# A change to a kernel

A Trainium2 kernel in raw Bass. Each change is traced through the code before it is run; then its result is given, and at the end why.

## The inputs

From the reference program:

~~~python
D_MODEL = 1024
BATCH = 1
SEQ = 512
DEPTH = 2
GRID_W = 64
CTX_LEN = 256
HEAD_DIM = 64
N_Q_HEADS = 8
N_KV_HEADS = 2
Q_GROUP = N_Q_HEADS // N_KV_HEADS
ATTN_W = N_Q_HEADS * HEAD_DIM
KV_W = N_KV_HEADS * HEAD_DIM
POOL_WINDOWS = (2, 4, 8, 16)
N_POOL_GROUPS = len(POOL_WINDOWS)
POOL_W = D_MODEL // 2
POOL_GROUP_W = POOL_W // N_POOL_GROUPS
CONV_W = D_MODEL // 2
CONV_K = 31
N_BRANCHES = 3
Q_END = ATTN_W
K_END = Q_END + KV_W
V_END = K_END + KV_W
P_END = V_END + POOL_W
C_END = P_END + 2 * CONV_W
IN_W = C_END + N_BRANCHES * D_MODEL
D_FF = -(-8 * D_MODEL // (3 * 256)) * 256
Q_BLOCK = 128
ROPE_THETA = 10000.0
EPS = 1e-6
kernel_name = 'hybrid_gqa_pool_conformer_prefix_dit'
_drawn_inputs = setup_inputs
def setup_inputs(seed: int = 0) -> dict:
    key = jax.random.key(seed)
    ks = jax.random.split(key, 32)
    f32 = jnp.float32
    D = D_MODEL
    def nrm(k, shape, scale):
        return jax.random.normal(k, shape, f32) * scale
    return {
        'x': nrm(ks[0], (BATCH, SEQ, D), 1.0),
        'c': nrm(ks[1], (BATCH, D), 1.0),
        'ctx': nrm(ks[2], (BATCH, CTX_LEN, D), 1.0),
        'c_ctx': nrm(ks[3], (D,), 1.0),
        'w_ada': nrm(ks[4], (DEPTH, D, 6 * D), 0.5 * D ** -0.5),
        'b_ada': nrm(ks[5], (DEPTH, 6 * D), 0.01),
        'g_pre1': 1.0 + nrm(ks[6], (DEPTH, D), 0.05),
        'g_post1': 1.0 + nrm(ks[7], (DEPTH, D), 0.05),
        'g_pre2': 1.0 + nrm(ks[8], (DEPTH, D), 0.05),
        'g_post2': 1.0 + nrm(ks[9], (DEPTH, D), 0.05),
        'w_in': nrm(ks[10], (DEPTH, D, IN_W), D ** -0.5),
        'q_norm': 1.0 + nrm(ks[11], (DEPTH, HEAD_DIM), 0.05),
        'k_norm': 1.0 + nrm(ks[12], (DEPTH, HEAD_DIM), 0.05),
        'w_attn_o': nrm(ks[13], (DEPTH, ATTN_W, D), ATTN_W ** -0.5),
        'pool_w': nrm(ks[14], (DEPTH, N_POOL_GROUPS, POOL_GROUP_W, POOL_GROUP_W), POOL_GROUP_W ** -0.5),
        'pool_scale': 1.0 + nrm(ks[15], (DEPTH, POOL_W), 0.05),
        'w_pool_o': nrm(ks[16], (DEPTH, POOL_W, D), POOL_W ** -0.5),
        'conv_dw': nrm(ks[17], (DEPTH, CONV_K, CONV_W), CONV_K ** -0.5),
        'conv_b': nrm(ks[18], (DEPTH, CONV_W), 0.01),
        'conv_ln_g': 1.0 + nrm(ks[19], (DEPTH, CONV_W), 0.05),
        'conv_ln_b': nrm(ks[20], (DEPTH, CONV_W), 0.01),
        'w_conv_o': nrm(ks[21], (DEPTH, CONV_W, D), CONV_W ** -0.5),
        'w_out': nrm(ks[22], (DEPTH, D, D), D ** -0.5),
        'w_ffn_in': nrm(ks[23], (DEPTH, D, 2 * D_FF), D ** -0.5),
        'w_ffn_out': nrm(ks[24], (DEPTH, D_FF, D), D_FF ** -0.5),
    }
def setup_inputs(seed=0):
    import zlib
    import numpy as np
    out = dict(_drawn_inputs(seed))
    spreads = {}
    factors = {'ctx': 4.27,
     'b_ada': 2.752,
     'g_post1': 2.727,
     'g_post2': 2.798,
     'q_norm': 8.0,
     'k_norm': 8.0,
     'pool_scale': 3.311,
     'conv_b': 8.0,
     'conv_ln_g': 4.166,
     'conv_ln_b': 28.013}
    for name, (base, spread) in spreads.items():
        noise = np.random.default_rng([zlib.crc32(name.encode()), seed]).standard_normal(out[name].shape)
        drawn = base * np.exp(spread * noise) if base else spread * noise
        out[name] = __import__('jax').numpy.asarray(drawn.astype(out[name].dtype))
    for name, factor in factors.items():
        out[name] = (out[name] * factor).astype(out[name].dtype)
    return out
~~~

## The kernel

This version passes the check below. Parts that the changes do not touch are left out, as marked.

~~~python
from contextlib import ExitStack, contextmanager
import numpy as np
import concourse.bass as bass
from concourse import mybir
F32 = mybir.dt.float32
F32R = mybir.dt.float32r
ACT = mybir.ActivationFunctionType
ALU = mybir.AluOpType
AX = mybir.AxisListType
P = 128
D = 1024
KT = D // P
CTX, LAT = 256, 512
T = CTX + LAT
LAYERS = 2
HD = 64
HEADS = 8
KV = 2
EPS = 1e-6
BR = 4
TAPS = 31
HALF = TAPS // 2
WIN = (2, 4, 8, 16)
D_FF = 2816
FT = D_FF // P
GROUPS = (8, 8, 6)
RING = 4
RAW = 2
ADA = 48
S_KV, S_Q, S_CONV, S_P0, S_POOL, S_P1, S_P2, S_OUT, S_FF = 0, 4, 8, 16, 32, 40, 56, 72, 80
FF_IN, FF_OUT = [], []
# ... lines 32 to 36 left out
SLABS = _s
POOL_ORDER = (("u", 3), ("u", 2), ("w", 3), ("u", 1), ("w", 2), ("u", 0), ("w", 1), ("w", 0))
ADA_PE, ADA_START = KT, 2 * KT
ADA_SLOTS = 6
ADA_STEPS = {}
for _ly, _phase, _first, _width, _steps in (
        (0, "p1", S_P1, 2, KT), (0, "out", S_OUT, 1, KT - 2), (0, "ffo0", FF_OUT[0], 1, KT),
        (0, "ffo1", FF_OUT[1], 1, KT), (1, "p1", SLABS + S_P1, 2, KT), (1, "out", SLABS + S_OUT, 1, 2)):
    for _j in range(_steps):
        ADA_STEPS[(_ly, _phase, _j)] = (ADA_START + 2 * len(ADA_STEPS), _first + _width * _j)
assert ADA_START + 2 * len(ADA_STEPS) == LAYERS * ADA
V_BADA, V_GPRE1, V_GPOST1, V_GPRE2, V_GPOST2 = 0, 48, 56, 64, 72
V_QN, V_KN, V_PS, V_DW = 80, 81, 82, 86
V_CB = V_DW + BR * TAPS
V_LG, V_LB = V_CB + BR, V_CB + 2 * BR
NV = V_LB + BR
C_ID, C_ONE, C_BLK, C_ROT, C_EDGE, C_COS, C_SIN = 0, 128, 256, 384, 512, 576, 576 + T
NC = C_SIN + T
TT = T // P
TOK = {"post1": 0, "post2": 0, "pre1": TT, "pre2": TT, "conv": 2 * TT, "k": 3 * TT, "q": 5 * TT}
NTOK = 5 * TT + TT * HEADS
GC, GL = HALF, HALF + CTX + HALF
GW = GL + LAT + HALF
CW = GW - 2 * HALF
UC, UL = 8, 8 + CTX + 8
UW = UL + LAT + 8
def slab_blocks(s):
    if S_P0 <= s < S_POOL or S_P1 <= s < S_OUT:
        return 4 if s % 2 else 8
    if S_POOL <= s < S_P1:
        return 1 if POOL_ORDER[s - S_POOL][0] == "w" else 8
    for g, n in enumerate(GROUPS):
        if FF_OUT[g] <= s < FF_OUT[g] + KT:
            return n
    return 8
def build(nc, io, known):
    noted, strides = {}, {}
    old_marks, old_strides = known
    class Tally:
        def __init__(self, name):
            self.name, self.sem, self.n = name, ctx.enter_context(nc.semaphore(name)), 0
            self.start, self.key, self.i = None, None, None
            tallies[name] = self
        def up(self, *name):
            self.n += 1
            if name:
                assert name not in noted, name
                noted[name] = (self.name, self.n, self.key)
            return self.sem, 1
        def ago(self, back=0):
            v = self.n - back
            if self.key is None:
                return self.sem, max(v, 1)
            return self.sem, self.i * old_strides.get((self.key, self.name), 0) + max(v, 1)
    tallies = {}
    def seen(*name, i=None, back=0):
        if name not in old_marks:
            assert not old_marks, name
            return tallies["rounded"].sem, 1
        tally, value, key = old_marks[name]
        if key is None or i is None:
            assert key is None or back == 0, name
            return tallies[tally].sem, value
        stride = old_strides[(key, tally)]
        return tallies[tally].sem, i * stride + (value - back * stride)
# ... lines 102 to 117 left out
    with ctx:
        def sb(name, shape, dt=F32):
            return ctx.enter_context(nc.sbuf_tensor(name, [P] + shape, dt))
        def overlay(name, size, *layouts):
            out = []
            for layout in layouts:
                with ExitStack() as open_:
                    for n, shape, dt in layout:
                        out.append(open_.enter_context(nc.sbuf_tensor(n, [P] + shape, dt)))
            sb(name, [size // 4])
            return out
# ... lines 129 to 155 left out
        raw = sb("w_raw", [RAW, KT * P])
# ... lines 157 to 159 left out
        const = sb("const", [NC])
        vec = sb("vec", [LAYERS, NV])
        cvec, silu_c = sb("cvec", [KT, 2]), sb("silu_c", [KT, 2])
        c_row = sb("c_row", [2, D])
        mod = sb("mod", [LAYERS, ADA, 2])
        gain = sb("gain", [LAYERS, 4, KT, 2])
        ust = sb("unit_stats", [4, 8])
        token_rs = sb("token_rs", [NTOK])
        ps = ctx.enter_context(nc.psum_tensor("ps", [P, 8, 512], F32))
        psf = ps[:].rearrange("p b n -> p (b n)")
        A = [psf[:, 0:1024], psf[:, 1024:2048]]
        B = psf[:, 2048:3072]
        O = psf[:, 3072:3584]
        DD = psf[:, 3584:4096]
        OD = psf[:, 3072:4096]
        def token_sum(kind, c, n):
            c += 2048 if kind in ("post1", "post2", "conv") else 3072
            return psf[:, c:c + n]
# ... lines 178 to 180 left out
        def sem(name):
            return ctx.enter_context(nc.semaphore(name))
# ... lines 183 to 190 left out
        ada_dot = Tally("ada_dot")
        pe_done = Tally("pe_done")
        act_tmp = Tally("act_tmp")
        act_hi = Tally("act_hi")
        act_out = Tally("act_out")
        dve_tmp = Tally("dve_tmp")
        dve_lo = Tally("dve_lo")
        dve_out = Tally("dve_out")
        pool_norm = Tally("pool_norm")
        dve_tap = Tally("dve_tap")
        def lo_of(ly):
            return 0 if ly == 0 else CTX
        def chunks(lo):
            return ([(0, CTX, 1)] if lo == 0 else []) + [(CTX, T, 0)]
        def at(w, c0, c1):
            return w[:, 256 + c0:256 + c1]
        def units(ly):
            out, b = [], 0
            for h in range(HEADS):
                for q0, nq, nk in ([(CTX, 4, T)] + ([(0, 2, CTX)] if ly == 0 else [])):
                    out += [(h, q0, nk, q, nq, b) for q in range(nq)]
                    b += 1
            return out
        def first_tile(n):
            return n // 2 + ADA_PE * (n % 2)
        def value_steps(us):
            todo, out = [], {}
            for u in range(2, len(us) + 2):
                if us[u - 2][3] == us[u - 2][4] - 1:
                    parts = 1 if us[u - 2][2] == CTX else 3
                    todo += [(u - 2, part, parts) for part in range(parts)]
                n = 1 if u < len(us) + 1 else len(todo)
                out[u], todo = todo[:n], todo[n:]
            return out
        def q_scale(unit):
            h, q0, nk, q, nq, b = unit
            c = TOK["q"] + (q0 // P + q) * HEADS + h
            return token_rs[:, c:c + 1]
        pool_adds, pool_lows = (1, 4), (1, 3, 5)
        def square(k):
            return ns[:, (0, 1, 4, 5)[k % 4]]
        def norm_tile(n):
            return ns[:, (2, 3, 6)[n % 3]]
        block = ctx.enter_context(nc.Block())
        @block.sync
        def _(sp):
            eng_name[id(sp)] = "sp"
            total = LAYERS * SLABS
            def load(s, blocks, i=None):
                if s >= RAW or i is not None:
                    sp.wait_ge(split, s - RAW + 1 if i is None else i * RING + (s - RAW + 1))
                src = io["w"][s] if i is None else io["w"][bass.ds(i * RING + s, 1)].rearrange(
                    "a p n -> (a p) n")
                sp.dma_start(raw[:, s % RAW, 0:blocks * P], src[:, 0:blocks * P]).then_inc(
                    w_loaded[s % RAW], 16)
            def load_ada(k):
                if k >= ADA_START + 2:
                    sp.wait_ge(*seen("ada", k - 2))
                sp.dma_start(ada_raw[:, k % 2, :], io["ada"][k // ADA, k % ADA]).then_inc(ada_loaded[k % 2], 16)
            def load_run(a, b):
                s = a
                while s < b:
                    pat = [slab_blocks((s + k) % SLABS) for k in range(RING)]
                    n = 0
                    while s % RING == 0 and s + RING * (n + 1) <= b and pat == [
                            slab_blocks((s + RING * n + k) % SLABS) for k in range(RING)]:
                        n += 1
                    if n >= 2 and s >= RAW:
                        with sp.Fori(0, n) as i:
                            for k in range(RING):
                                load(s + k, pat[k], i)
                        s += RING * n
                    else:
                        load(s, pat[0])
                        s += 1
            sp.dma_start(c_row[:], io["c_row"]).then_inc(c_row_loaded, 16)
            for n in range(ADA_START):
                if n >= ADA_SLOTS:
                    sp.wait_ge(*seen("ada", first_tile(n - ADA_SLOTS)))
                sp.dma_start(ada_first[:, n % ADA_SLOTS, :], io["ada"][0, first_tile(n)]).then_inc(
                    ada_first_loaded[n % ADA_SLOTS], 16)
            at_s = 0
            for k, slab in ADA_STEPS.values():
                stop = min(slab + RING + 1, total)
                load_run(at_s, stop)
                at_s = stop
                load_ada(k)
                load_ada(k + 1)
            load_run(at_s, total)
        @block.gpsimd
        def _(pool):
            eng_name[id(pool)] = "pool"
            def split_slab(s, i=None):
                pool.wait_ge(rounded.sem, s + 1 if i is None else i * RING + (s + 1))
                nc.gpsimd.tensor_tensor(wl[:, s % RING, :], raw[:, s % RAW, :], wh[:, s % RING, :],
                                        ALU.subtract).then_inc(split, 1)
            def split_run(a, b):
                n = (b - a) // RING
                if n:
                    with pool.Fori(0, n) as i:
                        for k in range(RING):
                            split_slab(a + k, i)
                for s in range(a + RING * n, b):
                    split_slab(s)
            def add_squares(ly, st, lo, k):
                pool.wait_ge(*seen("sq", ly, st, k))
                pool.wait_ge(*seen("sq", ly, st, k - 1))
                nc.gpsimd.tensor_tensor(square(k - 1)[:, lo:T], square(k - 1)[:, lo:T], square(k)[:, lo:T],
                                        ALU.add).then_inc(*pool_norm.up("sq2", ly, st, k - 1))
            def residual(ly, st, lo, reload, nxt=None):
                for k in range(KT):
                    if k in pool_adds:
                        if reload:
                            pool.wait_ge(x_loaded[k], reload)
                        pool.wait_ge(*seen("rt", ly, st, k))
                        nc.gpsimd.tensor_tensor(x[:, k, lo:T], x[:, k, lo:T], norm_tile(k)[:, lo:T], ALU.add).then_inc(
                            *pool_norm.up("x", ly, st, k))
                    if k % 2 and nxt:
                        add_squares(*nxt, lo, k)
            def lows(ly, st, lo):
                for k in pool_lows:
                    pool.wait_ge(*seen("hh", ly, st, k))
                    nc.gpsimd.tensor_tensor(hl[:, k, lo:T], norm_tile(k)[:, lo:T], hh[:, k, lo:T],
                                            ALU.subtract).then_inc(*pool_norm.up("hl", ly, st, k))
            for k in range(1, KT, 2):
                add_squares(0, "pre1", 0, k)
            at_s = 2
            split_run(0, at_s)
            lows(0, "pre1", 0)
            for ly in range(LAYERS):
                lo = lo_of(ly)
                stop = ly * SLABS + S_FF + RING - 1
                split_run(at_s, stop)
                residual(ly, "post1", lo, 16 * (ly + 2), (ly, "pre2"))
                lows(ly, "pre2", lo)
                at_s = min((ly + 1) * SLABS + RING - 1, LAYERS * SLABS)
                split_run(stop, at_s)
                residual(ly, "post2", lo, None, (1, "pre1") if ly == 0 else None)
                if ly == 0:
                    lows(1, "pre1", 0)
        @block.tensor
        def _(pe):
            eng_name[id(pe)] = "pe"
            last_use = {}
            def take(w, *name):
                if w in last_use:
                    pe.wait_ge(*seen("free", *last_use[w]))
                last_use[w] = name
            def gemm(out, slabs, xh, xl, cols, i=None, k_ready=None, start_k=0, n_k=None):
                kt = 0
                n_k = sum(nb for _, nb in slabs)
                for s, nb in slabs:
                    pe.wait_ge(split, s + 1 if i is None else i * RING + (s + 1))
                    for b in range(nb):
                        if k_ready is not None:
                            pe.wait_ge(*k_ready(kt))
                        for n, (w, m) in enumerate(((wh, xh), (wh, xl), (wl, xh))):
                            for c0, c1, _ in cols:
                                ins = nc.tensor.matmul(
                                    at(out, c0, c1), w[:, s % RING, b * P:(b + 1) * P], m[:, kt, c0:c1],
                                    start=(kt == 0 and n == 0), stop=(kt == n_k - 1 and n == 2))
                        kt += 1
                    ins.then_inc(used, 1)
            def gemm_pair(outs, slabs, k_ready, cols, i=None):
                n_k, kt = sum(nb for _, _, nb in slabs), 0
                for sa, sb, nb in slabs:
                    pe.wait_ge(split, sb + 1 if i is None else i * RING + (sb + 1))
                    for b in range(nb):
                        pe.wait_ge(*k_ready(kt))
                        for out, s in zip(outs, (sa, sb)):
                            for n, (w, m) in enumerate(((wh, hh), (wh, hl), (wl, hh))):
                                for c0, c1, _ in cols:
                                    ins = nc.tensor.matmul(
                                        at(out, c0, c1), w[:, s % RING, b * P:(b + 1) * P], m[:, kt, c0:c1],
                                        start=(kt == 0 and n == 0), stop=(kt == n_k - 1 and n == 2))
                            if b == nb - 1:
                                ins.then_inc(used, 1)
                        kt += 1
            def shift_tile(k):
                n = 2 * k
                pe.wait_ge(ada_first_loaded[n % ADA_SLOTS], 16 * (n // ADA_SLOTS + 1))
                for b in range(KT):
                    ins = nc.tensor.matmul(DD[:, 2 * k:2 * k + 2],
                                           ada_first[:, n % ADA_SLOTS, b * P:(b + 1) * P],
                                           silu_c[:, b, :], start=(b == 0), stop=(b == KT - 1))
                ins.then_inc(*ada_sum.up("ada", k))
            def sums(mat, src, cols, need, *name, w="B"):
                take(w, *name)
                pe.wait_ge(*seen(*need))
                for c0, c1, _ in cols:
                    ins = nc.tensor.matmul(at(B if w == "B" else OD, c0, c1), mat, src(c0, c1), start=True, stop=True)
                ins.then_inc(*pe_done.up(*name))
            def token_sums(src, lo, kind, start=True, stop=True):
                for t in range(lo // P, TT):
                    first, last = t == lo // P, t == TT - 1
                    ins = nc.tensor.matmul(token_sum(kind, TOK[kind] + t, 1), src[:, t * P:(t + 1) * P], ones[:, 0:1],
                                           start=start and first, stop=stop and last)
                return ins
            def head_sums(src, lo, col, per_tile):
                for t in range(lo // P, TT):
                    c = col + t * per_tile
                    ins = nc.tensor.matmul(token_sum("q", c, 2), src[:, t * P:(t + 1) * P],
                                           blk[:, 0:P:HD], start=True, stop=True)
                return ins
            def spread(lo, kind, *name, heads=1):
                take("B", "spread", *name)
                pe.wait_ge(*seen("rs", *name))
                rows = P // heads
                for t in range(lo // P, TT):
                    for h in range(heads):
                        c = TOK[kind] + t * heads + h
                        ins = nc.tensor.matmul(at(B, t * P, (t + 1) * P)[h * rows:(h + 1) * rows],
# ... lines 403 to 405 left out
            def square_sum(ly, st, lo, k):
                pe.wait_ge(*seen("sq2", ly, st, k))
                ins = token_sums(square(k), lo, st, start=(k == 0), stop=(k == KT - 2))
                ins.then_inc(*pe_done.up("sqsum", ly, st, k))
                noted[("stat", ly, st)] = noted[("sqsum", ly, st, k)]
            def t_cols(t):
                return lambda c0, c1: t[:, c0:c1]
# ... lines 413 to 418 left out
            pe.wait_ge(*seen("free", "ada", 0, 0))
            for ly in range(LAYERS):
                s0 = ly * SLABS
                lo = lo_of(ly)
                cols, full = chunks(lo), chunks(0)
                def pre_ready(k):
                    return seen("hl", ly, "pre1", k)
# ... lines 426 to 477 left out
                def transposes(u):
                    h, q0, nk, q, nq, b = us[u]
                    take("B", "pt", ly, u)
                    pe.wait_ge(*seen("normed", ly, u))
                    for k in range(nk // P):
                        ins = nc.tensor.transpose(at(B, k * P, (k + 1) * P), pr[:, u % 2, k * P:(k + 1) * P], ident)
                    ins.then_inc(*pe_done.up("pt", ly, u))
                def values(u, part, parts):
                    h, q0, nk, q, nq, b = us[u]
                    if b == 0 and part == 0:
                        take("OD", "pvs", ly)
                        del last_use["OD"]
                    if part == 0:
                        take("O", "pv", ly, b)
                        if b == 0:
                            pe.wait_ge(*seen("tile", ly, "v"))
                        pe.wait_ge(*seen("free", "pt", ly, u))
                    ph, pl = ((pt0h, pt0l), (pt1h, pt1l))[b % 2]
                    d0 = HD * (h // 4)
                    share = nk // P // parts
                    for k in range(part * share, (part + 1) * share):
                        for n, (v, p) in enumerate(((vh, ph), (vh, pl), (vl, ph))):
                            ins = nc.tensor.matmul(O[0:HD, 0:nq * P], v[:, k, d0:d0 + HD], p[:, k, 0:nq * P],
                                                   start=(k == 0 and n == 0), stop=(k == nk // P - 1 and n == 2))
                    if part == parts - 1:
                        ins.then_inc(*pe_done.up("pv", ly, b))
# ... lines 504 to 518 left out
                def branch(b, xh, xl, j, i=None, parity=0, ready=None):
                    s = s0 + (S_P0, S_P1, S_P2)[b] + (2 * j if i is None else 2 * parity)
                    gemm(A[0], [(s, 8)], hh, hl, cols, i)
                    if i is None:
                        take(1, "value", ly, b, j)
                    else:
                        pe.wait_ge(*seen("free", "value", ly, b, 1 - parity, i=i, back=1 - parity))
                    gemm(A[1], [(s + 1, 4)], xh, xl, cols, i, ready)
                def branch_loop(b, xh, xl, ready):
                    for w in range(2):
                        take(w, "gate" if w == 0 else "value", ly, b, 1)
                    pe.wait_ge(*ready)
                    with repeat(pe, KT // 2, ly, "branch", b) as i:
                        for c in range(2):
                            pe.wait_ge(*seen("free", "gate", ly, b, 1 - c, i=i, back=1 - c))
                            branch(b, xh, xl, None, i, c)
# ... lines 535 to 578 left out
                    def ff_in(i, ready=None):
                        if ready:
                            for name in ("ffa", "ffb"):
                                pe.wait_ge(*seen("free", name, ly, g, 1, i=i, back=1))
                            gemm_pair(A, [(s, s + 1, 8)], ready, cols, i)
                        for c in range(1 if ready else 0, 2):
                            pe.wait_ge(*seen("free", "ffa", ly, g, 1 - c, i=i, back=1 - c))
                            gemm(A[0], [(s + 2 * c, 8)], hh, hl, cols, i)
                            pe.wait_ge(*seen("free", "ffb", ly, g, 1 - c, i=i, back=1 - c))
                            gemm(A[1], [(s + 2 * c + 1, 8)], hh, hl, cols, i)
# ... lines 589 to 596 left out
                        take(j % 2, "ffo", ly, g, j)
                        gemm(A[j % 2], [(s + j, nf)], midh, midl, cols,
                             k_ready=(lambda k: seen("midl", ly, g, k % 2, i=k // 2)) if j == 0 else None)
                    for k in range(2):
                        pe.wait_ge(*seen("free", *last_use.pop(k)))
                pe.wait_ge(*seen("ysum", ly, "post2"))
                token_sums(t3, lo, "post2").then_inc(*pe_done.up("stat", ly, "post2"))
                spread(lo, "post2", ly, "post2")
        @block.scalar
        def _(act):
            eng_name[id(act)] = "act"
            nxt = [0]
            total = LAYERS * SLABS
            def round_slab(s, i=None):
                nb = slab_blocks(s % SLABS) if s >= RING else 8
                if i is None:
                    act.wait_ge(w_loaded[s % RAW], 16 * (s // RAW + 1))
                    if s >= RING:
                        act.wait_ge(used, s - RING + 1)
                else:
                    act.wait_ge(w_loaded[s % RAW], i * (16 * RING // RAW) + 16 * (s // RAW + 1))
                    act.wait_ge(used, i * RING + (s - RING + 1))
                nc.scalar.activation(wh[:, s % RING, 0:nb * P], raw[:, s % RAW, 0:nb * P],
                                     ACT.Copy).then_inc(*rounded.up())
            def rounds(s):
                while nxt[0] <= min(s, total - 1):
                    round_slab(nxt[0])
                    nxt[0] += 1
            def result_of(s, i=None):
                if i is None:
                    rounds(s + RING - 1)
                else:
                    round_slab(s + RING - 1, i)
                act.wait_ge(used, s + 1 if i is None else i * RING + (s + 1))
            def sq_in(st, lo, x_ready, store=False):
                for k in range(KT):
                    act.wait_ge(*x_ready(k))
                    if store:
                        act.dma_start(io["xs"][:, k, :], x[:, k, :]).then_inc(x_stored, 16)
                    if k >= 4:
                        act.wait_ge(*seen("sqsum", *st, k // 2 * 2 - 4))
                    nc.scalar.activation(square(k)[:, lo:T], x[:, k, lo:T],
                                         ACT.Square).then_inc(*act_tmp.up("sq", *st, k))
            def root(kind, n, *name, scale=1.0):
                act.wait_ge(*seen("var", *name))
                buf = token_rs[:, TOK[kind]:TOK[kind] + n]
                nc.scalar.activation(buf, buf, ACT.Sqrt, scale=scale).then_inc(*act_tmp.up("rs", *name))
            def h_high(ly, st, lo, shift):
                for k in range(KT):
                    act.wait_ge(*seen("t", ly, st, k))
                    t = norm_tile(k)
                    for c0, c1, s in chunks(lo):
                        ins = nc.scalar.activation(t[:, c0:c1] if k in pool_lows else hh[:, k, c0:c1], t[:, c0:c1],
                                                   ACT.Identity, bias=mod[:, ly, shift + k, s:s + 1])
                        if k in pool_lows:
                            ins.then_inc(*act_tmp.up())
                    if k in pool_lows:
                        act.wait_ge(*act_tmp.ago())
                        ins = nc.scalar.activation(hh[:, k, lo:T], t[:, lo:T], ACT.Copy)
                    ins.then_inc(*act_hi.up("hh", ly, st, k))
            act.dma_start(cvec[:], io["c"]).then_inc(const_loaded, 16)
            act.dma_start(vec[:], io["vec"]).then_inc(const_loaded, 16)
            act.dma_start(const[:], io["const"]).then_inc(const_loaded, 16)
            for k in range(KT):
                act.dma_start(x[:, k, :], io["x"][:, k, :]).then_inc(x_loaded[k], 16)
            act.wait_ge(const_loaded, 16 * 3)
            nc.scalar.activation(silu_c[:], cvec[:], ACT.Tanh, scale=0.5).then_inc(*act_tmp.up("ctanh"))
            act.wait_ge(c_row_loaded, 16)
            for n in range(2):
                nc.scalar.activation(psf[:, 1024 * n:1024 * (n + 1)], c_row[:, n, :], ACT.Tanh, scale=0.5).then_inc(
                    *act_tmp.up("c_tanh", n))
            for ly in range(LAYERS):
                s0 = ly * SLABS
                lo = lo_of(ly)
                cols, full = chunks(lo), chunks(0)
                if ly == 0:
                    sq_in((0, "pre1"), 0, lambda k: (x_loaded[k], 16))
                    rounds(1)
                root("pre1", TT, ly, "pre1")
                h_high(ly, "pre1", 0, 0)
                rounds(s0 + RING - 1)
                prev = None
                for n, name in enumerate(["k", "v", "q0", "q1", "q2", "q3"]):
                    w, l0 = A[n % 2], (0 if name in "kv" else lo)
                    result_of(s0 + (S_KV + 2, S_KV + 3, S_Q, S_Q + 1, S_Q + 2, S_Q + 3)[n])
                    if prev:
                        act.wait_ge(*seen("tile", ly, prev))
                    if name == "v":
                        nc.scalar.activation(t1[:, 0:T], at(w, 0, T), ACT.Copy).then_inc(
                            *act_out.up("free", "gemm", ly, name))
                        noted[("vcopy", ly)] = noted[("free", "gemm", ly, name)]
                        act.wait_ge(*seen("vt", ly))
                        nc.scalar.activation(vh[:].rearrange("p a b -> p (a b)"), at(B, 0, T),
                                             ACT.Copy).then_inc(*act_hi.up("vh", ly))
                    else:
                        nc.scalar.activation(t1[:, l0:T], at(w, l0, T), ACT.Square).then_inc(
                            *act_tmp.up("tsq", ly, name))
                        gcol = V_KN if name == "k" else V_QN
                        nc.scalar.activation(t2[:, l0:T], at(w, l0, T), ACT.Copy,
                                             scale=vec[:, ly, gcol:gcol + 1]).then_inc(
                            *act_out.up("free", "gemm", ly, name))
                        if name == "k":
                            root("k", 2 * TT, ly, "k")
                        act.wait_ge(*seen("roped", ly, name))
                        if name == "k":
                            for kv in range(KV):
                                for p in range(2):
                                    ins = nc.scalar.activation(kk[64 * p:64 * p + 64, 2 * kv, :],
                                                               t2[64 * kv:64 * kv + 64, 0:T], ACT.Copy)
                        else:
                            j = int(name[1])
                            for p in range(2):
                                ins = nc.scalar.activation(qs[64 * p:64 * p + 64, 2 * j + p, l0:T],
                                                           t2[64 * p:64 * p + 64, l0:T], ACT.Copy)
                        ins.then_inc(*act_hi.up("hi", ly, name))
                    prev = name
                root("q", HEADS * TT, ly, "q", scale=1.0 / HD)
                result_of(s0 + S_CONV)
                act.wait_ge(*seen("stat", ly, "q3"))
                nc.scalar.activation(t1[:, lo:T], at(A[0], lo, T), ACT.Tanh, scale=0.5).then_inc(
                    *act_out.up("free", "cgate", ly, 0))
                result_of(s0 + S_CONV + 1)
                us = units(ly)
                act.wait_ge(*seen("tile", ly, "q3"))
                if ly:
                    act.wait_ge(x_stored, 16 * KT)
                def o_out(b, h, q0, nq):
                    act.wait_ge(*seen("pv", ly, b))
                    p = 64 * (h % 2)
                    nc.scalar.activation(o_raw[p:p + 64, h // 2, q0:q0 + nq * P], O[0:HD, 0:nq * P],
                                         ACT.Copy).then_inc(*act_out.up("free", "pv", ly, b))
                plan = value_steps(us)
                for u in range(len(us) + 3):
                    if u < len(us):
                        h, q0, nk, q, nq, b = us[u]
                        act.wait_ge(*seen("negmax", ly, u))
                        if u >= 2:
                            act.wait_ge(*seen("pt", ly, u - 2))
                        nc.scalar.activation(pr[:, u % 2, 0:nk], at(A[u % 2], 0, nk), ACT.Exp,
                                             bias=ust[:, 1, u % 8:u % 8 + 1], scale=q_scale(us[u]),
                                             accum_out=ust[:, 2, u % 8:u % 8 + 1]).then_inc(
                            *act_out.up("free", "scores", ly, u))
                    if 1 <= u <= len(us):
                        h, q0, nk, q, nq, b = us[u - 1]
                        act.wait_ge(*seen("pt", ly, u - 1))
                        if q == 0 and b >= 2:
                            act.wait_ge(*seen("pv", ly, b - 2))
                        ph = (pt0h, pt1h)[b % 2]
                        nc.scalar.activation(ph[:, 0:nk // P, q * P:(q + 1) * P],
                                             at(B, 0, nk).rearrange("p (k q) -> p k q", q=P),
                                             ACT.Copy).then_inc(*act_hi.up("pth", ly, u - 1))
                    for v, part, parts in plan.get(u - 1, ()):
                        if part == parts - 1:
                            h, q0, nk, q, nq, b = us[v]
                            o_out(b, h, q0, nq)
                act.wait_ge(*act_out.ago())
                for j in range(BR):
# ... lines 754 to 799 left out
                def ln_y():
                    act.wait_ge(*seen("taps", ly))
                    for j in range(BR):
                        for c0, c1, s in cols:
                            src = 0 if s else GL - GC
                            ins = nc.scalar.activation(ct[:, j, c0:c1], cacc[:, j, src:src + c1 - c0],
                                                       ACT.Identity, scale=0.5,
                                                       bias=vec[:, ly, V_CB + j:V_CB + j + 1])
                        ins.then_inc(*act_tmp.up("cy", ly, j))
                def ln_sq():
                    for j in range(BR):
                        act.wait_ge(*seen("cc", ly, j))
                        if j >= 2:
                            act.wait_ge(*seen("cqadd", ly, j - 2))
                        nc.scalar.activation(cacc[:, 2 + j % 2, lo:T], ct[:, j, lo:T], ACT.Square).then_inc(
                            *act_tmp.up("csq", ly, j))
                def ln_act(j):
                    act.wait_ge(*seen("cn", ly, j))
                    if j >= 2:
                        act.wait_ge(*seen("cm", ly, j - 2))
                    nc.scalar.activation(ct[:, j, lo:T], ct[:, j, lo:T], ACT.Identity,
                                         scale=vec[:, ly, V_LG + j:V_LG + j + 1],
                                         bias=vec[:, ly, V_LB + j:V_LB + j + 1]).then_inc(*act_tmp.up())
                    act.wait_ge(*act_tmp.ago())
                    nc.scalar.activation(cacc[:, 2 + j % 2, lo:T], ct[:, j, lo:T], ACT.Tanh,
                                         scale=0.5).then_inc(*act_tmp.up("cth", ly, j))
                    act.wait_ge(*seen("cm", ly, j))
                    nc.scalar.activation(ych[:, j, lo:T], ct[:, j, lo:T], ACT.Copy, scale=0.5).then_inc(
                        *act_hi.up("ych", ly, j))
                for j in range(KT):
                    result_of(s0 + S_P1 + 2 * j)
                    if j >= 2:
                        act.wait_ge(*seen("free", "value", ly, 1, j - 2))
                    tt = (t1, t3)[j % 2]
                    nc.scalar.activation(tt[:, lo:T], at(A[0], lo, T), ACT.Tanh, scale=0.5).then_inc(
                        *act_out.up("free", "gate", ly, 1, j))
                    result_of(s0 + S_P1 + 2 * j + 1)
                    if j == 0:
                        ln_y()
                    elif j == 2:
                        ln_sq()
                    elif j == 3:
                        root("conv", TT, ly, "conv")
                    elif j in (5, 6):
                        ln_act(2 * (j - 5))
                        ln_act(2 * (j - 5) + 1)
                branch_loop(2)
                def y_out(j, w, scale, st):
                    if j >= 2:
                        act.wait_ge(*seen("yadd", ly, st, j - 2))
                    nc.scalar.activation((t1, t2)[j % 2][:, lo:T], at(w, lo, T), ACT.Square,
                                         scale=scale).then_inc(*act_tmp.up("ysq", ly, st, j))
                    nc.scalar.activation(acc[:, j, lo:T], at(w, lo, T), ACT.Copy, scale=scale).then_inc(
                        *act_out.up("free", "out", ly, j))
                for j in range(KT):
                    result_of(s0 + S_OUT + j)
                    if j == 0:
                        act.wait_ge(*seen("ml", ly, 1, i=KT // 2 - 1))
                    y_out(j, A[j % 2], 0.5, "post1")
                for k in range(KT):
                    act.dma_start(x[:, k, lo:T], (io["x"] if ly == 0 else io["xs"])[:, k, lo:T]).then_inc(
                        x_loaded[k], 16)
                root("post1", TT, ly, "post1")
                sq_in((ly, "pre2"), lo, lambda k: seen("x", ly, "post1", k))
                root("pre2", TT, ly, "pre2")
                h_high(ly, "pre2", lo, 3 * KT)
                for g, nf in enumerate(GROUPS):
                    s = s0 + FF_IN[g]
                    with repeat(act, nf // 2, ly, "ffin", g) as i:
                        for c in range(2):
                            f = bass.ds(i * 2 + c, 1)
                            result_of(s + 2 * c, i)
                            act.wait_ge(*seen("free", "ffa", ly, g, 1 - c, i=i, back=1 - c))
                            nc.scalar.activation(t1[:, lo:T], at(A[0], lo, T), ACT.Tanh, scale=0.5).then_inc(
                                *act_tmp.up("fth", ly, g, c))
                            round_slab(s + 2 * c + 1 + RING - 1, i)
                            act.wait_ge(*seen("free", "ffb", ly, g, c, i=i))
                            nc.scalar.activation(midh[:, f, lo:T].rearrange("p a t -> p (a t)"), t3[:, lo:T],
                                                 ACT.Copy).then_inc(*act_hi.up("midh", ly, g, c))
                    nxt[0] += RING * (nf // 2)
                    for j in range(KT):
                        result_of(s0 + FF_OUT[g] + j)
                        if g == 0:
                            nc.scalar.activation(acc[:, j, lo:T], at(A[j % 2], lo, T), ACT.Copy).then_inc(
                                *act_out.up("free", "ffo", ly, g, j))
                        elif g == 2:
                            act.wait_ge(*seen("free", "ffo", ly, g, j))
                            if j >= 2:
                                act.wait_ge(*seen("yadd", ly, "post2", j - 2))
                            nc.scalar.activation((t1, t2)[j % 2][:, lo:T], acc[:, j, lo:T], ACT.Square).then_inc(
                                *act_tmp.up("ysq", ly, "post2", j))
                root("post2", TT, ly, "post2")
                if ly == 0:
                    sq_in((1, "pre1"), 0, lambda k: seen("x", 0, "post2", k), store=True)
                else:
                    for k in range(KT):
                        act.wait_ge(*seen("x", ly, "post2", k))
                        act.dma_start(io["out"][:, k, :], x[:, k, CTX:T]).then_inc(out_stored, 16)
                    act.wait_ge(out_stored, 16 * KT)
        @block.vector
        def _(dve):
            eng_name[id(dve)] = "dve"
            v = nc.vector
            def link(ins, tally, *name):
                ins.then_inc(*tally.up(*name))
                dve.wait_ge(*tally.ago())
            def variance(kind, first, cols, n, *name):
                dve.wait_ge(*seen("stat", *name))
                c = TOK[kind] + first
                buf = token_rs[:, c:c + cols]
                link(v.tensor_scalar(buf, token_sum(kind, c, cols), 1.0 / n, EPS, ALU.mult, ALU.add), dve_tmp)
                link(v.reciprocal(buf, buf), dve_tmp, "var", *name)
            def normalise(ly, st, lo, which, shift):
                dve.wait_ge(*seen("spread", ly, st))
                def low(k):
                    dve.wait_ge(*seen("hh", ly, st, k))
                    for c0, c1, s in chunks(lo):
                        ins = v.scalar_tensor_tensor(out=hl[:, k, c0:c1], in0=norm_tile(k)[:, c0:c1],
                                                     scalar=mod[:, ly, shift + k, s:s + 1], in1=hh[:, k, c0:c1],
                                                     op0=ALU.add, op1=ALU.subtract)
                        ins.then_inc(*(dve_lo.up("hl", ly, st, k) if s == 0 else dve_lo.up()))
                for k in range(KT):
                    if k >= 3:
                        dve.wait_ge(*seen("hl", ly, st, k - 3))
                    for c0, c1, s in chunks(lo):
                        ins = v.scalar_tensor_tensor(
                            out=norm_tile(k)[:, c0:c1], in0=x[:, k, c0:c1],
                            scalar=gain[:, ly, which, k, s:s + 1], in1=at(B, c0, c1),
                            op0=ALU.mult, op1=ALU.mult)
                        ins.then_inc(*(dve_tmp.up("t", ly, st, k) if s == 0 else dve_tmp.up()))
                    if k and k - 1 not in pool_lows:
                        low(k - 1)
                noted[("free", "spread", ly, st)] = noted[("t", ly, st, KT - 1)]
                low(KT - 1)
            def residual(ly, st, lo, which, reload):
                dve.wait_ge(*seen("spread", ly, st))
                for k in range(KT):
                    if k >= 3:
                        dve.wait_ge(*seen("x", ly, st, k - 3))
                    for c0, c1, s in chunks(lo):
                        ins = v.scalar_tensor_tensor(
                            out=norm_tile(k)[:, c0:c1], in0=acc[:, k, c0:c1],
                            scalar=gain[:, ly, which, k, s:s + 1], in1=at(B, c0, c1),
                            op0=ALU.mult, op1=ALU.mult)
                        ins.then_inc(*(dve_tmp.up("rt", ly, st, k) if s == 0 else dve_tmp.up()))
                    if k not in pool_adds:
                        dve.wait_ge(*dve_tmp.ago())
                        if reload:
                            dve.wait_ge(x_loaded[k], reload)
                        v.tensor_tensor(x[:, k, lo:T], x[:, k, lo:T], norm_tile(k)[:, lo:T], ALU.add).then_inc(
                            *dve_tmp.up("x", ly, st, k))
                noted[("free", "spread", ly, st)] = noted[("rt", ly, st, KT - 1)]
            def modulation(ly, g):
                m = mod[:, ly, 8 * g:8 * g + 8, :]
                b = vec[:, ly, V_BADA + 8 * g:V_BADA + 8 * g + 8]
                first = ly == 0 and g == 0
                if first:
                    dve.wait_ge(*seen("ada", 8 * g + 7))
                src = DD[:, 0:16].rearrange("p (t s) -> p t s", s=2) if first else m
                for s in range(2):
                    ins = v.tensor_tensor(m[:, :, s], src[:, :, s], b, ALU.add)
                    ins.then_inc(*(dve_out.up("free", "ada", ly, g) if s else dve_out.up()))
                dve.wait_ge(*dve_out.ago())
                if g in (0, 3):
                    return
                which, col = {1: (0, V_GPRE1), 2: (1, V_GPOST1), 4: (2, V_GPRE2), 5: (3, V_GPOST2)}[g]
                for s in range(2):
                    gv = vec[:, ly, col:col + KT]
# ... lines 968 to 974 left out
            def ada_dots(k, tile, scratch):
                for s in range(2):
                    link(v.tensor_tensor_reduce(out=scratch, in0=tile, in1=c_row[:, s, :], scale=1.0, scalar=0.0,
                                                op0=ALU.mult, op1=ALU.add,
                                                accum_out=mod[:, k // ADA, k % ADA, s:s + 1]),
                         ada_dot, *(("ada", k) if s else ()))
            def ada_step(*step):
                if step not in ADA_STEPS:
                    return
                for k in (ADA_STEPS[step][0], ADA_STEPS[step][0] + 1):
                    dve.wait_ge(ada_loaded[k % 2], 16 * ((k - ADA_START) // 2 + 1))
                    ada_dots(k, ada_raw[:, k % 2, :], OD)
                    if k % KT == KT - 1:
                        modulation(k // ADA, k % ADA // KT)
# ... lines 989 to 995 left out
            for n in range(2):
# ... lines 997 to 999 left out
                link(v.tensor_scalar(c_row[:, n, :], c_row[:, n, :], 0.5, None, ALU.mult), dve_tmp)
            for k in range(ADA_PE, ADA_START):
                n = 2 * (k - ADA_PE) + 1
                dve.wait_ge(ada_first_loaded[n % ADA_SLOTS], 16 * (n // ADA_SLOTS + 1))
# ... lines 1004 to 1007 left out
            for ly in range(LAYERS):
                s0 = ly * SLABS
                lo = lo_of(ly)
                cols, full = chunks(lo), chunks(0)
# ... lines 1012 to 1089 left out
                def tap(j, t, shift):
                    w = vec[:, ly, bass.ds(V_DW + j * TAPS + t, 1)]
                    src = cg[:, j, bass.ds(shift + a0, CW - a0)]
                    return v.scalar_tensor_tensor(out=cacc[:, j, a0:CW], in0=src, scalar=w,
                                                  in1=cacc[:, j, a0:CW], op0=ALU.mult, op1=ALU.add)
                FIRST = TAPS - 5 * (KT // 2)
# ... lines 1096 to 1187 left out
                def ln_sum():
                    dve.wait_ge(*seen("cy", ly, BR - 1))
                    link(v.tensor_tensor(ca[0], cy[0], cy[1], ALU.add), dve_tmp)
                    link(v.tensor_tensor(ca[0], ca[0], cy[2], ALU.add), dve_tmp)
                    link(v.tensor_tensor(ca[0], ca[0], cy[3], ALU.add), dve_tmp, "cysum", ly)
                def ln_centre():
                    dve.wait_ge(*seen("cmu", ly))
                    link(v.tensor_scalar(ca[1], at(B, lo, T), 1.0 / (BR * P), None, ALU.mult), dve_out,
                         "free", "cmu", ly)
                    for j in range(BR):
                        v.tensor_tensor(cy[j], cy[j], ca[1], ALU.subtract).then_inc(*dve_tmp.up("cc", ly, j))
                def ln_squares():
                    for j in range(BR):
                        dve.wait_ge(*seen("csq", ly, j))
                        ins = (v.tensor_copy(ca[0], ca[2]) if j == 0 else
                               v.tensor_tensor(ca[0], ca[0], ca[2 + j % 2], ALU.add))
                        link(ins, dve_tmp, "cqadd", ly, j)
                    noted[("cqsum", ly)] = noted[("cqadd", ly, BR - 1)]
                def ln_scale():
                    dve.wait_ge(*seen("spread", ly, "conv"))
                    for j in range(BR):
                        v.tensor_tensor(cy[j], cy[j], at(B, lo, T), ALU.mult).then_inc(*dve_tmp.up("cn", ly, j))
                    noted[("free", "spread", ly, "conv")] = noted[("cn", ly, BR - 1)]
                def ln_silu(j):
                    dve.wait_ge(*seen("cth", ly, j))
                    link(v.scalar_tensor_tensor(out=cy[j], in0=ca[2 + j % 2], scalar=1.0, in1=cy[j], op0=ALU.add,
                                                op1=ALU.mult), dve_tmp, "cm", ly, j)
                    dve.wait_ge(*seen("ych", ly, j))
                    v.scalar_tensor_tensor(out=ycl[:, j, lo:T], in0=cy[j], scalar=0.5, in1=ych[:, j, lo:T],
                                           op0=ALU.mult, op1=ALU.subtract).then_inc(*dve_lo.up("ycl", ly, j))
# ... lines 1218 to 1236 left out
                def y_add(st, j):
                    dve.wait_ge(*seen("ysq", ly, st, j))
                    ins = (v.tensor_copy(t3[:, lo:T], t1[:, lo:T]) if j == 0 else
                           v.tensor_tensor(t3[:, lo:T], t3[:, lo:T], (t1, t2)[j % 2][:, lo:T], ALU.add))
                    link(ins, dve_tmp, "yadd", ly, st, j)
                    if j == KT - 1:
                        noted[("ysum", ly, st)] = noted[("yadd", ly, st, j)]
# ... lines 1244 to 1282 left out
def program(nc, scratch, io):
    known = build(scratch[0], scratch[1], ({}, {}))
    build(nc, io, known)
# ... lines 1286 to 1289 left out
    def put(s, w, cols, k0=0, k1=KT):
        n = k1 - k0
        out[s, :, 0:n * P] = w[k0 * P:k1 * P, cols:cols + P].reshape(n, P, P).transpose(1, 0, 2).reshape(P, n * P)
# ... lines 1293 to 1318 left out
def constants():
# ... lines 1320 to 1329 left out
    for g, w in enumerate(WIN):
        for t in range(8):
            c[:, C_EDGE + 16 * g + t] = w / min(w, t + w // 2)
            c[:, C_EDGE + 16 * g + 8 + t] = w / min(w, (8 - t) + w // 2)
    n_freq = HD // 4
    inv = (1.0 / (np.float32(10000.0) ** (np.arange(n_freq, dtype=np.float32) / np.float32(n_freq)))).astype(np.float32)
# ... lines 1336 to 1344 left out
def kernel(**inputs):
# ... lines 1346 to 1348 left out
    def fm(v):
        return v.T.reshape(-1, P, v.shape[0]).transpose(1, 0, 2)
    def fv(v):
        return v.reshape(-1, P).T
    w = np.zeros((LAYERS * SLABS, P, KT * P), np.float32)
    vec = np.zeros((P, LAYERS, NV), np.float32)
    ada = np.empty((LAYERS, ADA, P, KT * P), np.float32)
    for l in range(LAYERS):
        slabs_of(l, *(a[k][l] for k in ("w_in", "w_attn_o", "pool_w", "w_pool_o", "w_conv_o", "w_out",
                                        "w_ffn_in", "w_ffn_out")), w[l * SLABS:(l + 1) * SLABS])
        ada[l] = a["w_ada"][l].T.reshape(ADA, P, D)
        vec[:, l, V_BADA:V_BADA + ADA] = fv(a["b_ada"][l])
# ... lines 1361 to 1375 left out
    def core():
        nc = Bacc("TRN2", target_bir_lowering=False, num_devices=1, dynamic_dma_scratch_size=1024)
        io = {k: nc.dram_tensor(f"in_{k}", v.shape, F32, kind="ExternalInput").ap() for k, v in arrays.items()}
        io["xs"] = nc.dram_tensor("x_between", (P, KT, T), F32).ap()
        io["out"] = nc.dram_tensor("out", (P, KT, LAT), F32, kind="ExternalOutput").ap()
        return nc, io
# ... lines 1382 to 1387 left out
~~~

## The check

Each version is built for the chip and then run in the instruction-level simulator with its race detector on. The run must end, and the outputs must be finite and agree with the reference within bounds. A version can fail by a data race, a semaphore race, a deadlock, NaN or inf, wrong values, a read of memory that it has not written, or a refusal by the build. The simulator fills memory that was never written with NaN and refuses most reads of bytes that still belong to an earlier tile. The race detector takes semaphore waits and drains, with what follows from them, as order. Queue order serves between TensorE's matmuls and transposes, except in the row-tile case below; on another engine it does not order a compute instruction's write after an earlier compute instruction's read, whatever the distance. It also counts as data races, when nothing orders them, two engines on one PSUM bank and 32-partition quadrant, reads included; two matmuls from different row tiles of one tiling mode into one bank and quadrant; and two Pool instructions in which different Q7 cores both read or both write the same 16 partitions, the cores being counted from each operand's start partition. A wait on an engine's compute instruction covers its earlier compute instructions. Most reads of SBUF or PSUM bytes last written under another tensor's name are refused, padding included.

## Change 1, to the kernel above

~~~diff
--- before.py
+++ after.py
@@ -264,12 +264,17 @@
                         load(s, pat[0])
                         s += 1
             sp.dma_start(c_row[:], io["c_row"]).then_inc(c_row_loaded, 16)
+            load(0, KT)
+            load(1, KT)
             for n in range(ADA_START):
+                if n == ADA_START // 2:
+                    load(2, 4)
+                    load(3, 4)
                 if n >= ADA_SLOTS:
                     sp.wait_ge(*seen("ada", first_tile(n - ADA_SLOTS)))
                 sp.dma_start(ada_first[:, n % ADA_SLOTS, :], io["ada"][0, first_tile(n)]).then_inc(
                     ada_first_loaded[n % ADA_SLOTS], 16)
-            at_s = 0
+            at_s = RING
             for k, slab in ADA_STEPS.values():
                 stop = min(slab + RING + 1, total)
                 load_run(at_s, stop)
@@ -312,18 +317,19 @@
                     pool.wait_ge(*seen("hh", ly, st, k))
                     nc.gpsimd.tensor_tensor(hl[:, k, lo:T], norm_tile(k)[:, lo:T], hh[:, k, lo:T],
                                             ALU.subtract).then_inc(*pool_norm.up("hl", ly, st, k))
+            split_run(0, 2)
             for k in range(1, KT, 2):
                 add_squares(0, "pre1", 0, k)
-            at_s = 2
-            split_run(0, at_s)
+            split_run(2, RING)
             lows(0, "pre1", 0)
+            at_s = RING
             for ly in range(LAYERS):
                 lo = lo_of(ly)
                 stop = ly * SLABS + S_FF + RING - 1
                 split_run(at_s, stop)
                 residual(ly, "post1", lo, 16 * (ly + 2), (ly, "pre2"))
                 lows(ly, "pre2", lo)
-                at_s = min((ly + 1) * SLABS + RING - 1, LAYERS * SLABS)
+                at_s = min((ly + 1) * SLABS + RING, LAYERS * SLABS)
                 split_run(stop, at_s)
                 residual(ly, "post2", lo, None, (1, "pre1") if ly == 0 else None)
                 if ly == 0:
@@ -670,11 +676,11 @@
                 lo = lo_of(ly)
                 cols, full = chunks(lo), chunks(0)
                 if ly == 0:
+                    rounds(1)
                     sq_in((0, "pre1"), 0, lambda k: (x_loaded[k], 16))
-                    rounds(1)
+                    rounds(RING - 1)
                 root("pre1", TT, ly, "pre1")
                 h_high(ly, "pre1", 0, 0)
-                rounds(s0 + RING - 1)
                 prev = None
                 for n, name in enumerate(["k", "v", "q0", "q1", "q2", "q3"]):
                     w, l0 = A[n % 2], (0 if name in "kv" else lo)
@@ -888,6 +894,7 @@
                                 act.wait_ge(*seen("yadd", ly, "post2", j - 2))
                             nc.scalar.activation((t1, t2)[j % 2][:, lo:T], acc[:, j, lo:T], ACT.Square).then_inc(
                                 *act_tmp.up("ysq", ly, "post2", j))
+                rounds(s0 + SLABS + RING - 1)
                 root("post2", TT, ly, "post2")
                 if ly == 0:
                     sq_in((1, "pre1"), 0, lambda k: seen("x", 0, "post2", k), store=True)
~~~

### Trace

1. The hunks in order.
 - `sync`: `load(0, KT)` and `load(1, KT)` now come before the `ada_first` loop. `load(2, 4)` and `load(3, 4)` come at n = 8. `at_s` starts at 4. Touched: `raw`, `w_loaded`, `split`.
 - `gpsimd`: `split_run(0, 2)` precedes the squares, and `split_run(2, RING)` precedes `lows`. `at_s` becomes 4, and at a layer's end `(ly+1)*SLABS + RING`. Touched: `raw`, `wh`, `wl`, `rounded`, `split`.
 - `scalar`: `rounds(1)` moves before `sq_in`, `rounds(RING - 1)` follows it, and the call after `h_high` goes.
 - `scalar`, layer end: `rounds(s0 + SLABS + RING - 1)` is added before `root("post2")`.

2. Early loads. `load(0)` and `load(1)` have s < RAW, so neither waits; they fill `raw[:,0]` and `raw[:,1]`, 1024 columns each, with 16 on each `w_loaded`. `load(2, 4)` waits split >= 1 and `load(3, 4)` waits split >= 2. Split 1 is Pool's subtract on slab 0, which itself waited for rounded >= 1, so both readers of `raw[:,0]` are finished before the DMA overwrites it. The same holds for slot 1. The Trainium skill's DMA page warns that two DMAs in flight on one semaphore can fill each other's count; here slab 0's count must be complete before slab 2 is issued, so `w_loaded[0]` takes 16, then 32, without mixing.

3. Width 4. `slab_blocks(2)` and `slab_blocks(3)` return 8, but the new loads carry 4 blocks, 512 columns. `round_slab` uses nb = 8 for s < RING, so it reads `raw[:,0,0:1024]`: columns 0..511 from slab 2, 512..1023 left from slab 0. These bytes are written, under the same tensor, because `load(0, KT)` is full width; no NaN and no foreign name results. `wh` and `wl` slots 2 and 3 are thus also written in full.

4. Does any matmul use the upper half of slabs 2 and 3? The call for k and v and `slabs_of` are left out. The printed evidence: K and V need 8 blocks each of D = 1024, yet four slabs are reserved (`S_KV = 0`, `S_Q = 4`). `scalar` takes k after used >= 3 (`S_KV + 2`) and v after used >= 4. `gemm_pair` posts `used` for sa, then sb, per pair, so pairs (0,1) and (2,3) give 1, 2, 3, 4, with k ending on slab 2 and v on slab 3. Its `kt` indexes `hh[:, kt]`, which has 8 tiles, so the two nb values sum to 8. An even division is 4 and 4, and `put` has `k0, k1` for such part slabs. With 4 and 4 the stale half is never multiplied. An uneven division is not excluded by a printed line, but nothing suggests one.

5. Can the start deadlock? SP: n = 0..5 free, n = 6 waits for tile 0 (PE), n = 7 for tile 8 (DVE), then `load(2)` and `load(3)` wait for split 1 and 2. Those need Pool's first two instructions, which need ACT's `rounds(1)`, which needs only `w_loaded` of slabs 0 and 1 after the constant loads and the tanh calls. None of them needs tiles n >= 8. Pool then does the squares; ACT's `sq_in` at k >= 4 waits for `sqsum`, which PE can give even if every `shift_tile` comes first, since SP goes on after split 2.
 Next, ACT `rounds(3)` waits `w_loaded` >= 32 on both slots. SP reaches those loads with tiles 0 and 8 only. Pool's `split_run(2, 4)` waits rounded 3 and 4, given before `root` and `h_high`; `lows` then waits for `hh`, given afterwards. PE's second pair waits split >= 4, issued before `lows`. Lines 413 to 418 and 1012 onwards are left out, but no new wait depends on a later instruction of theirs beyond tiles 0 and 8.

6. SP from slab 4. Before, `load_run(0, 45)` took slabs 0..3 singly, because s = 0 fails `s >= RAW` and 1, 2, 3 fail `s % RING == 0`. At 4 it entered the loop with pattern 8,8,8,8 and n = 3 (4..15), then 8,4,8,4 for 16..31. Starting at 4 gives the same sequence. First trip, s = 4, i = 0: wait split >= 3; last k = 3, i = 2: slab 15 waits split >= 14. No slab is repeated or skipped.

7. Pool counts. `split_run(0,2)`: n = 0, singles 0 and 1. `split_run(2,4)`: 2 and 3. Layer 0 stop = 80 + 3 = 83: from 4, n = 19, slabs 4..79, middle trip i = 9 has 40..43 with rounded >= 41..44, then 80, 81, 82. The slot index uses `s % RING` with a = 4, steps of 4, so slots stay aligned. Lines 32 to 36 are left out; with two input slabs per f and 8 output slabs per group the ring gives SLABS = 80 + 24 + 24 + 20 = 148. Then `split_run(83, 152)`: 17 trips 83..150, then 151. Layer 1: 152 to 231, then to min(300, 296) = 296. Every slab is split once, in order.

8. The added round of slab 151. The last `result_of(147)` has rounded through 150 and waited used >= 148. `rounds(151)` needs `w_loaded[1]` >= 16*76 and used >= 148. The wait on `used` is already met, so `wh` slot 3 is free of slab 147; Pool's write to `wl` slot 3 follows through `rounded`. Is slab 151 loaded by then? SP waits split >= 150, slab 149, which Pool does before `residual`. SP must also be past `load_ada` of the last "ffo1" step, k = 74 and 75, which waits for tiles 72 and 73 of step 6; layer 0's group 1 lies before group 2, and the following `load_run` reaches 193 before another `load_ada`. Thus 151 arrives without layer 1 work.
 Pool must finish split 151 before residual post2, and ACT rounds 151 before `root("post2")`, so no cycle arises there. Without that added call Pool would have waited on a round that came only after `h_high`; the call closes it.

9. Removed call. In layer 1, `rounds(s0 + 3)` after `h_high` would round 151; `nxt` is already 152. The next is `result_of(150)`, rounds to 153: slab 152 waits used >= 149 and 153 waits used >= 150, from PE's first pair, whose splits 150 are done and whose `hl` 1 and 3 come from Pool `lows(1)` before `split_run(152, ...)`, 0 and 2 from `vector`. In layer 1's end `min(s, total-1)` = 295 makes the added call empty. In layer 0, `result_of(2)` rounds 4 and 5 as before.

10. Side orders. The moved rounds touch only `wh` and `raw`; `sq_in` touches `x` and the `ns` squares. Named marks are recounted by the first `build`, and `split`, `used` and `rounded` use slab numbers checked above. Operands are the existing forms. No buffer grows. `ada_first`'s placement is left out (lines 129 to 159), but slots 0 and 1 were already rounded without an order after its last tiles, so an overlay with `wh` is unlikely.

11. Weighing. The semaphore counts close on both layers and no cycle appears. The riskiest new access is the half-width load of slabs 2 and 3: stale-byte safety closes with `load(0, KT)`, and the meaning of 4 rests on the `used` counts and the 8-tile sum rather than on a printed call. Forecast: it passes, with wrong values as the residual risk.

Verdict before the run: it passes the check (chance of passing: 88 in 100).

### Result

The version passed the check.

## Why change 1 passed

A near version read memory that it had not written, or went out of bounds:

~~~text
RuntimeError: Attempt to read data for sbuf tensor w_raw (id: 42) accessed memory that's partially uninitialized
~~~

From that version to this one:

~~~diff
--- before.py
+++ after.py
@@ -265,6 +265,6 @@
                         s += 1
             sp.dma_start(c_row[:], io["c_row"]).then_inc(c_row_loaded, 16)
-            load(0, 4)
-            load(1, 4)
+            load(0, KT)
+            load(1, KT)
             for n in range(ADA_START):
                 if n == ADA_START // 2:
~~~

The easiest place to break is width. `slab_blocks` returns 8 for slabs 0 to 3, and `round_slab` sets 8 blocks for every `s < RING`, so `scalar` reads all 1024 columns of a `raw` slot. Pool's subtract in `split_slab` also reads the whole slot. The change brings slabs 2 and 3 in with only 4 blocks, 512 columns.

What keeps those reads legal is `load(0, KT)` and `load(1, KT)`. They write both `raw` slots in full, under the same tensor name, before slabs 2 and 3 reuse them. The upper halves are then stale but written.

The near version differs only in giving those two loads width 4. Columns 512 to 1023 of each slot were then unwritten, and the run stopped on `w_raw` being "partially uninitialized". The message names no instruction; likely it is the first `round_slab`. The rule is the check's: a version can fail by a read of memory that it has not written.

The reuse itself is ordered: `load(2, 4)` waits for `split` at 1 and `load(3, 4)` for 2, counts that Pool raises after its own reads and after `rounded`. At the layer boundary the added `rounds(s0 + SLABS + RING - 1)` rounds slab 151, which Pool must split before it reaches its residual. That the stale halves are never multiplied rests on a left-out call; the pass agrees with it.

On a chip. No chip run of this version is shown, and a pass in the simulator leaves that open.

The trace in hindsight. The forecast was right. Step 3 decided it: it found that `round_slab` reads 1024 columns, that slabs 2 and 3 write 512, and that `load(0, KT)` supplies the rest, which is exactly what the near run removes. The counts recomputed agree, among them SLABS 148, `split` 3 and 14, 19 and 17 trips, and ada tiles 72 to 75. Step 4 rested on the left-out k and v call and `slabs_of`; the passing values settle that the 4-block width suffices for this input. Step 5 leaned on left-out lines 413 to 418 and 1012 onwards for the start; the run ended, which settles that doubt in the simulator. Step 10's remark on `ada_first` was a guess about an unseen layout.

To carry over. When a staging load is narrowed, compare its width with every consumer's read width, and find which earlier full-width load of the same slot wrote the remaining bytes before the first full read.
